# A change to a kernel

A Trainium2 kernel in raw Bass. Each change is traced through the code before it is run; then its result is given, and at the end why.

## The inputs

From the reference program:

~~~python
D_MODEL = 1024
BATCH = 1
SEQ = 256
DEPTH = 2
CHUNK = 64
EPS = 1e-6
HEAD_DIM = 64
ATTN_WIDTH = D_MODEL // 2
ATTN_HEADS = ATTN_WIDTH // HEAD_DIM
ROPE_DIM = HEAD_DIM // 4
ROPE_THETA = 500000.0
IDX_HEADS = 4
IDX_DIM = 64
IDX_SCALE = (IDX_DIM ** -0.5) * (IDX_HEADS ** -0.5)
TOPK_MAX = 256
QBLOCK = 64
CONV_WIDTH = D_MODEL // 2
CONV_GROUPS = 8
CONV_K = 3
N_BRANCH = 2
MLP_HIDDEN = 4 * D_MODEL
PROJ_SIZES = (ATTN_WIDTH, ATTN_WIDTH, ATTN_WIDTH, IDX_HEADS * IDX_DIM, IDX_DIM, IDX_HEADS,
              CONV_WIDTH, CONV_WIDTH, CONV_WIDTH, N_BRANCH * D_MODEL)
IN_COLS = sum(PROJ_SIZES)
DEPTH_2 = 1
N_HEADS_A = 8
N_KV_A = 2
GROUP_A = N_HEADS_A // N_KV_A
N_HEADS_B = 8
WINDOW = 128
WIN_BLOCK = 128
T5_BUCKETS = 32
T5_MAX_DIST = 128
GRID_W = 64
NA_ROWS = 8
NA_COLS = 16
PEER_HEADS = 8
PEER_KEYS = 128
N_EXPERTS = PEER_KEYS * PEER_KEYS
PEER_QDIM = 256
PEER_HALF = PEER_QDIM // 2
PEER_TOPK = 16
PEER_CHUNK = 128
NEG = -1e30
W_QA = N_HEADS_A * HEAD_DIM
def setup_inputs(seed=0):
    out = dict(first_inputs(seed))
    for name, value in second_inputs(seed + 1).items():
        if name != "x":
            out[name + "_2"] = value
    return out
def setup_inputs(seed=0):
    import zlib
    import numpy as np
    out = dict(_drawn_inputs(seed))
    spreads = {}
    factors = {'norm1_g_2': 4.387,
     'sink_a_2': 64.0,
     'out_norm_a_2': 58.667,
     'out_norm_b_2': 51.328,
     'final_g_2': 23.235,
     'norm2_g_2': 13.419}
    for name, (base, spread) in spreads.items():
        noise = np.random.default_rng([zlib.crc32(name.encode()), seed]).standard_normal(out[name].shape)
        drawn = base * np.exp(spread * noise) if base else spread * noise
        out[name] = __import__('jax').numpy.asarray(drawn.astype(out[name].dtype))
    for name, factor in factors.items():
        out[name] = (out[name] * factor).astype(out[name].dtype)
    return out
~~~

## The kernel

This version passes the check below. Parts that the changes do not touch are left out, as marked.

~~~python
import math
import numpy as np
from contextlib import ExitStack
import concourse.bass as bass
from concourse import mybir
F32 = mybir.dt.float32
F32R = mybir.dt.float32r
U32 = mybir.dt.uint32
ALU = mybir.AluOpType
ACT = mybir.ActivationFunctionType
AX = mybir.AxisListType
ENG = mybir.EngineType
P = 128
T, D = 256, 1024
NT, KD = T // P, D // P
LAYERS = 2
H, DH = 8, 64
W = H * DH
KW = W // P
# ... lines 20 to 25 left out
ROPE, ROPE_THETA = DH // 4, 500000.0
# ... lines 27 to 30 left out
PH, PK, PT = 8, 128, 16
# ... lines 32 to 38 left out
PIECE = 1024
RING = 4
# ... lines 41 to 49 left out
FIRST = PH * SEL_PIECES + RING
assert KH - 4 == ADA_PER_LAYER * KD + 4 and KD % ADA_RING == 0
class Line:
    def __init__(self, eng, sem):
        self.eng, self.sem, self.n, self.seen = eng, sem, 0, {}
    def wait(self, *marks):
        for mark in marks:
            if mark is None:
                continue
            sem, value = mark
            if isinstance(value, int):
                if self.seen.get(sem.name, 0) >= value:
                    continue
                self.seen[sem.name] = value
            self.eng.wait_ge(sem, value)
    def done(self, instruction):
        instruction.then_inc(self.sem, 1)
        self.n += 1
        return self.sem, self.n
    def go(self, marks, method, *args, **kw):
        self.wait(*marks)
        return self.done(method(*args, **kw))
    def restart(self):
        self.n, self.seen = 0, {}
def build(nc, stream, x_in, gains2, gain_cols, conv_w, w_ada, b_ada, c_cols, kept_in, rope_in, na_mask_in,
          t5_in, t5_hot, rpb_pad, sinks, sub_keys, gain_out, out):
    ctx = ExitStack()
    with ctx:
        def sb(c, name, shape, dt=F32):
            return c.enter_context(nc.sbuf_tensor(name, shape, dt))
        def sem(name):
            return ctx.enter_context(nc.semaphore(name))
# ... lines 82 to 87 left out
        w_hi = sb(ctx, "w_hi", [P, RING, PIECE], F32R)
        w_lo = sb(ctx, "w_lo", [P, RING, PIECE], F32R)
        u_hi = sb(ctx, "u_hi", [P, KD, T], F32R)
# ... lines 91 to 95 left out
        gains = kept[:, 2 * P + PT:].rearrange("p (g k) -> p g k", g=2 * LAYERS)
        first_gain = gains[:, 0, :]
        st = sb(ctx, "st", [P, 10, NT])
# ... lines 99 to 102 left out
        bank = [ctx.enter_context(nc.psum_tensor(f"bank{i}", [P, 512], F32)) for i in range(8)]
        landed = [sem(f"landed{i}") for i in range(RING)]
        s_hi = sem("s_hi")
        s_split = sem("s_split")
        s_used = sem("s_used")
# ... lines 108 to 111 left out
        s_t5, s_t5w, s_t5b, s_na, s_gain2, s_sink, s_naw, s_sk = (sem(n) for n in (
# ... lines 113 to 124 left out
        s_t5c = sem("s_t5c")
# ... lines 126 to 136 left out
        PE = Line(nc.tensor, sem("s_pe"))
        AC = Line(nc.scalar, sem("s_ac"))
        VE = Line(nc.vector, sem("s_ve"))
        lines = (PE, AC, VE)
        compute = bass.OrderedEngineSet([ENG.PE, ENG.Activation, ENG.DVE])
        V, S, M, G = nc.vector, nc.scalar, nc.tensor, nc.gpsimd
        at = {"piece": 0, "quads": 0}
        bank_marks = [[None, None], [None, None]]
        def dyn(k):
            return at["quads"] * k
        def split_hi(c):
            s = c % RING
            nc.scalar.wait_ge(landed[s], dyn(16) + 16 * (c // RING + 1))
            if c >= RING:
                nc.scalar.wait_ge(s_used, dyn(RING) + (c - RING + 1))
            nc.scalar.activation(w_hi[:, s, :], raw[:, s, :], ACT.Copy).then_inc(s_hi, 1)
        def split_lo(c):
            s = c % RING
            nc.vector.wait_ge(s_hi, dyn(RING) + (c + 1))
            nc.vector.tensor_tensor(w_lo[:, s, :], raw[:, s, :], w_hi[:, s, :].bitcast(F32),
                                    ALU.subtract).then_inc(s_split, 1)
        def split(c):
            split_hi(c)
            split_lo(c)
        def next_piece(last=False):
# ... lines 162 to 165 left out
            nc.tensor.wait_ge(s_split, dyn(RING) + (c + 1))
            return c % RING
        def used(instruction):
            instruction.then_inc(s_used, 1)
            return s_used, dyn(RING) + at["piece"]
        def mm3(o, lh, ll, rh, rl, start, stop):
            M.matmul(o, lh, rh, start=start, stop=False, skip_group_check=True)
            M.matmul(o, lh, rl, start=False, stop=False, skip_group_check=True)
            return M.matmul(o, ll, rh, start=False, stop=stop, skip_group_check=True)
        def piece_b(o, rhs_hi, rhs_lo, kt=KD, parts=1, last=False, ready=None):
            s = next_piece(last)
            for part in range(parts):
                for k in range(kt):
                    if ready is not None:
                        PE.wait(*ready[k])
                    col = (part * kt + k) * P
# ... lines 182 to 184 left out
        def two_pieces(outs, ready):
            slots = [next_piece(), next_piece()]
            n = dyn(RING) + at["piece"]
            for k in range(KD):
                PE.wait(*ready[k])
                w = slice(k * P, (k + 1) * P)
                for o, s in zip(outs, slots):
                    i = mm3(o, w_hi[:, s, w], w_lo[:, s, w], u_hi[:, k, :], u_lo[:, k, :], k == 0, k == KD - 1)
                    if k == KD - 1:
                        i.then_inc(s_used, 1)
            return (s_used, n - 1), (s_used, n)
        def piece_a(o, lhs, ks, width, first, final, banks=()):
            s = next_piece()
            for j, k in enumerate(ks):
                for tt in range(NT):
# ... lines 200 to 202 left out
                    for n in range(width // 512):
                        col = j * width + n * 512
# ... lines 205 to 216 left out
        norm_late, junk_mark, got_sums = [], [None], [None]
        free = {}
        def take(i):
            PE.wait(*free.get(i, ()))
        def keep_clock(b, n):
            for _ in range(n):
                M.matmul(bank[b][:, :], one_r[:, 0:1].to_broadcast([P, P]), one_r[:, 0:1].to_broadcast([P, 512]),
                         start=True, stop=True, skip_group_check=True)
        def transposes(b, sources, marks):
            take(b)
            PE.wait(*marks)
# ... lines 228 to 230 left out
        def split_bank(src, hi, lo, mark, extra=()):
            m = AC.go((mark, *extra), S.activation, hi, src, ACT.Copy)
            return VE.go((m, mark), V.tensor_tensor, lo, src, hi.bitcast(F32), ALU.subtract), m
        def root(ss, n, m, width=1):
            v, minus_half, y, t = (ss[:, j, 0:n] for j in (1, 2, 3, 4))
            guess = ROOT_GUESS + 0.5 * math.log2(width) * 2 ** 23
            m1 = VE.go((m,), V.tensor_scalar, y.bitcast(U32), v.bitcast(U32), -0.5, guess, ALU.mult, ALU.add)
            m = VE.go((m,), V.tensor_scalar, minus_half, v, -0.5 / width, None, ALU.mult)
            VE.wait(m1)
            marks = [m] * n
            for _ in range(3):
                for i in range(n):
                    c = slice(i, i + 1)
                    marks[i] = VE.go((marks[i],), V.scalar_tensor_tensor, t[:, c], y[:, c], minus_half[:, c], y[:, c],
                                     ALU.mult, ALU.mult)
                for i in range(n):
                    c = slice(i, i + 1)
                    marks[i] = VE.go((marks[i],), V.scalar_tensor_tensor, y[:, c], t[:, c], 1.5, y[:, c],
                                     ALU.add, ALU.mult)
            return marks[n - 1]
        def squares(src, junk, row, marks, tt):
            for n in range(2):
                cols = slice(n * 512, (n + 1) * 512)
                m = AC.go((marks[tt][n], junk_mark[0]), S.activation, junk, src[:, tt, cols], ACT.Square,
                          accum_out=st[:, row + n, tt:tt + 1])
                junk_mark[0] = m
            return m
        def token_roots(m):
            m = VE.go((m,), V.scalar_tensor_tensor, st[:, 1, :], st[:, 5, :], D * EPS, st[:, 6, :], ALU.add, ALU.add)
            return root(st, NT, m, D)
        def add_chunk(x, tt, n, scale=None):
            b = 2 * tt + n
            cols = x[:, tt, n * 512:(n + 1) * 512]
            if scale is None:
                m = VE.go((bank_marks[tt][n],), V.tensor_tensor, cols, cols, bank[b][:, :], ALU.add)
            else:
                m = VE.go((bank_marks[tt][n], scale[1]), V.scalar_tensor_tensor, cols, bank[b][:, :],
                          scale[0][:, tt:tt + 1], cols, ALU.mult, ALU.add)
            free[b] = (m,)
            return m
        def held_pieces(count, lhs, acc, steps, whole=False, ahead=True):
# ... lines 272 to 274 left out
            for tt in range(NT):
                for n in range(2):
                    cols = slice(n * 512, (n + 1) * 512)
                    for j in range(count):
                        if tt == n == 0 and j:
                            nc.tensor.wait_ge(s_split, dyn(RING) + (c + j + 1))
# ... lines 281 to 283 left out
                        if tt + n == NT:
                            i.then_inc(s_used, 1)
# ... lines 286 to 288 left out
        def added_and_turned(count, lhs, acc, x, gain, first_bank, scale=None):
            marks, turned, ready = [[None, None], [None, None]], {}, []
            turn_bank = (first_bank, 9 - first_bank, 6, 7, 0, 1, 2, 3)
            def turn(k, tt):
                if tt == 0:
                    take(turn_bank[k])
                PE.wait(marks[tt][k // 4], (s_kept, 16))
                i = M.transpose(bank[turn_bank[k]][:, tt * P:(tt + 1) * P], x[:, tt, k * P:(k + 1) * P], ident)
                if tt == NT - 1:
                    turned[k] = PE.done(i)
            def lower(k):
                src = bank[turn_bank[k]][:, 0:T]
                m1 = AC.go((turned[k],), S.activation, u_hi[:, k, :], src, ACT.Copy, scale=gain[:, k:k + 1])
                m = VE.go((m1, turned[k]), V.scalar_tensor_tensor, u_lo[:, k, :], src, gain[:, k:k + 1],
                          u_hi[:, k, :].bitcast(F32), ALU.mult, ALU.subtract)
                free[turn_bank[k]] = (m1, m)
                ready.append((m1, m))
            def steps():
                marks[0][0] = add_chunk(x, 0, 0, scale)
# ... lines 308 to 317 stand in the diff
            splits = held_pieces(count, lhs, acc, steps())
            for k in range(4):
                turn(k, 1)
            for k in range(4, 7):
                turn(k, 0)
            for k in range(4):
                lower(k)
            for k in range(4, 7):
                turn(k, 1)
            turn(7, 0)
            turn(7, 1)
            for k in range(4, KD):
# ... lines 330 to 337 stand in the diff
            return [[bank[0][:, :], bank[1][:, :]], [bank[2][:, :], bank[3][:, :]]]
        SAME_GROUP = [slice(h, h + 2) for h in range(0, H, 2)]
        SAME_PARITY = [slice(h, h + 3, 2) for h in (0, 1, 4, 5)]
        def attention(tt, nk, q, k, v, bias, bias_mark, buf, o, marks, pairs, sink=None):
            p, pt = buf["p"], buf["pt"]
            mx, nm, sm, ri, es = (buf["rows"][:, j, :] for j in range(5))
            for hp in range(H // 2):
                sbank = buf["score_banks"][hp]
                take(sbank)
                PE.wait(*marks)
                for e, h in enumerate(range(H)[pairs[hp]]):
                    i = M.matmul(bank[sbank][:, e * nk:(e + 1) * nk], q(h), k(h), start=True, stop=True,
                                 skip_group_check=True)
# ... lines 351 to 368 left out
            for h in range(H):
                m1 = AC.go((m,), S.activation, p[:, h, 0:nk], p[:, h, 0:nk], ACT.Exp,
                           bias=nm[:, h:h + 1], accum_out=sm[:, h:h + 1])
# ... lines 372 to 380 left out
            for kt in range(nk // P):
                for g in range(2):
# ... lines 383 to 386 left out
                    src = bank[b][:, :].rearrange("p (h n) -> p h n", h=4)
# ... lines 388 to 397 left out
            PE.wait(*buf["pt_marks"].values())
# ... lines 399 to 420 left out
        xn = sb(ph1, "xn", [P, NT, D])
# ... lines 422 to 429 left out
        gate1 = sb(ph1, "gate1", [P, D])
        gcol = sb(ph1, "gcol", [P, 2, KD])
        acol = sb(ph1, "acol", [P, 4, KD])
# ... lines 433 to 461 left out
        for tt in range(NT):
# ... lines 463 to 467 left out
        def load_piece(i, s):
            nc.sync.wait_ge(s_split, i * RING + (s + 1 - RING))
# ... lines 470 to 476 left out
        hot = buf["p"][0:DH, 0:2, :].rearrange("p a n -> p (a n)")
        t5 = buf["p"][0:DH, 2, 0:H]
        t5_row = buf["p"][0:H, 3:5, :].rearrange("p a n -> p (a n)")
        G.wait_ge(s_x[1], 16)
        G.dma_start(hot, t5_hot).then_inc(s_t5, 16)
        G.dma_start(t5, t5_in).then_inc(s_t5, 16)
# ... lines 483 to 487 left out
        G.wait_ge(s_t5c, 1)
        G.dma_start(t5_dram.rearrange("a (h n) -> (a h) n", h=H), t5_row).then_inc(s_t5w, 16)
        def after_piece(n):
            G.wait_ge(s_used, n)
# ... lines 492 to 511 left out
        def store_ada(g):
# ... lines 513 to 515 left out
            G.dma_start(ada_dram[g:g + 1, :], b_ada[g:g + 1, :], accum_op=ALU.add).then_inc(s_biased, 16)
# ... lines 517 to 525 left out
        x_marks = [[(s_x[tt], 16)] * 2 for tt in range(NT)]
        space_junk = work[:, :, :].rearrange("p a n -> p (a n)")
        ones = VE.go((), V.memset, one[:, :], 1.0)
        ones = VE.go((ones,), V.tensor_copy, one_r[:, :], one[:, :])
        PE.wait(ones)
        keep_clock(4, 20)
# ... lines 532 to 540 stand in the diff
            m = VE.go((m1, i, (s_kept, 16)), V.scalar_tensor_tensor, u_lo[:, k, :], bank[b][:, 0:T],
                      first_gain[:, k:k + 1], u_hi[:, k, :].bitcast(F32), ALU.mult, ALU.subtract)
            free[b] = (m1, m)
            u_ready.append((m1, m))
        for c in range(1, AHEAD):
            split(c)
        for tt in range(NT):
            got_sums[0] = squares(x, space_junk, 5, x_marks, tt)
        for layer in range(LAYERS):
            U = (u_hi, u_lo)
            got = {}
            def main_part():
# ... lines 553 to 585 left out
                for tt in range(NT):
                    mv = AC.go((m, got["rm"]), S.activation, v_sb[:, tt, :], bank[tt][:, :], ACT.Copy,
                               scale=rm[:, 0, tt:tt + 1])
# ... lines 589 to 632 left out
                def sigmoid_part(f, m):
                    got["gate"] = AC.go((m,), S.activation, gate[:, f:f + 2, :], gate[:, f:f + 2, :], ACT.Tanh,
                                        scale=0.5)
# ... lines 636 to 659 left out
            def rope_of(name, dst, f, parts, b):
                n = parts * T
                d = dst[:, :] if name == "ik" else dst[:, f:f + 2, :].rearrange("p a n -> p (a n)")
                PE.wait(got[name, f], (s_rope, 32))
                VE.wait((s_rope, 32))
# ... lines 665 to 674 left out
            def rope_of_ik():
                b = 6
                PE.wait(got["ik", 0], got["iw"], (s_rope, 32))
                VE.wait((s_rope, 32))
# ... lines 679 to 690 left out
            def side_part():
# ... lines 692 to 695 left out
                diag = score[:, 0, :].rearrange("p (t n) -> p t n", t=NT)
                for tt in range(NT):
                    m = VE.go((got["rm"],), V.tensor_scalar, diag[:, tt, :], ident, rm[:, 0, tt:tt + 1],
# ... lines 699 to 702 left out
                take(6)
                PE.wait(m)
                for tt in range(NT):
                    i = M.matmul(bank[6][:, tt * P:(tt + 1) * P], one[:, 0:1].to_broadcast([P, P]),
                                 diag[:, tt, :], start=True, stop=True, skip_group_check=True)
                t = PE.done(i)
                m = VE.go((t,), V.tensor_copy, R, bank[6][:, 0:T])
# ... lines 710 to 721 stand in the diff
                    i = M.transpose(bank[6][:, tt * 32:tt * 32 + 32], ikT[DH:DH + 32, tt * P:(tt + 1) * P],
                                    ident[DH:DH + 32, DH:DH + 32])
                t = got["iw"] = PE.done(i)
                for tt in range(NT):
                    iw_m = VE.go((t, got["rm"]), V.tensor_scalar, iw[:, tt, :],
                                 bank[6][:, tt * 32:tt * 32 + IH], rm[:, 1, tt:tt + 1],
                                 DH ** -0.5 * IH ** -0.5, ALU.mult, ALU.mult)
                free[6] = (iw_m,)
# ... lines 730 to 733 left out
                for tt in range(NT):
                    nk = (tt + 1) * P
                    PE.wait(got["iq", 0, "r"], got["ik", 0, "r"])
                    b = (2, 3)
                    for h in range(IH):
# ... lines 739 to 742 left out
                        i = M.matmul(bank[bb][:, (h // 2) * nk:(h // 2 + 1) * nk],
                                     iqT[r0:r0 + DH, h // 2, tt * P:(tt + 1) * P],
                                     ikT[r0:r0 + DH, 0:nk], start=True, stop=True,
                                     skip_group_check=True)
# ... lines 747 to 749 left out
                    for h in range(IH):
                        src = bank[b[h % 2]][:, (h // 2) * nk:(h // 2 + 1) * nk]
# ... lines 752 to 754 left out
                        if h:
                            m = VE.go((m,), V.tensor_tensor, sc, sc, work[:, 0, 0:nk], ALU.add)
                    free[b[0]] = free[b[1]] = (m,)
                    yield
                    m = VE.go((m,), V.memset, score[0:CHUNK, tt, nk - CHUNK:nk], OUT_OF_BLOCK)
                    src = sc
                    for r in range(TOPK // 8):
                        m = VE.go((m,), V.max, top8[:, :], src)
                        dst = work[:, r % 2, 0:nk]
                        m = VE.go((m,), V.match_replace, dst, top8[:, :], src, TAKEN)
                        src = dst
                        if r % 4 == 3 or tt and r % 2:
                            yield
                    bs = sbias[:, tt, 0:nk]
# ... lines 769 to 774 stand in the diff
                rope_of("k", kT, 2, 2, 6)
                yield
                rope_of("q", qT, 0, 2, 7)
                yield
                rope_of("q", qT, 2, 2, 6)
                yield
                VE.wait((s_t5w, 16))
                ready = [got[n, f, "r"] for n in "qk" for f in (0, 2)] + [got["v"]]
# ... lines 783 to 803 left out
            PE.wait(*got["o"], *got["y"])
            merged, u_marks = [], []
            def split_merged(g):
                src = cc[:, g % 2, :].rearrange("p (a n) -> p a n", a=2)
# ... lines 808 to 813 left out
            for g in range(KD // 2):
# ... lines 815 to 823 left out
                m = VE.go((ma, got["gate"], got.get(("cc", e))), V.scalar_tensor_tensor, cc[:, e, :],
                          g0, 1.0, bank[pb][:, :], ALU.add, ALU.mult)
                free[pb] = (m,)
                m1 = VE.go((mc,), V.scalar_tensor_tensor, rot[:, e, :], g1, 1.0, bank[pc][:, :],
                           ALU.add, ALU.mult)
                free[pc] = (m1,)
                m = VE.go((m, m1), V.tensor_tensor, cc[:, e, :], cc[:, e, :], rot[:, e, :], ALU.add)
                merged.append(m)
                if g:
                    split_merged(g - 1)
            split_merged(KD // 2 - 1)
            acc = acc_banks()
            held = 2
            for k in range(KD - held):
# ... lines 838 to 850 stand in the diff
                if not first:
                    nc.scalar.wait_ge(s_act, (tile - 2) * 3 + 3)
                nc.scalar.activation(relu[:, q, :], bank[4 + q][:, 0:T], ACT.Relu).then_inc(s_relu, 1)
                nc.vector.wait_ge(s_relu, tile + 1)
                nc.vector.tensor_tensor(relu[:, q, :], relu[:, q, :], bank[4 + q][:, 0:T],
                                        ALU.mult).then_inc(s_act, 1)
                nc.vector.wait_ge(s_act, tile * 3 + 1)
                if not first and own is None:
                    nc.vector.wait_ge(s_used, m[1] + 1)
# ... lines 860 to 862 left out
            def down(q, tile, first):
# ... lines 864 to 871 left out
            def ada_piece(g, k):
# ... lines 873 to 880 left out
                else:
                    nc.vector.wait_ge(s_ada, n)
                    nc.vector.scalar_tensor_tensor(total, ada_raw[:, k % ADA_RING, :], c_act[:, k:k + 1], total,
                                                   ALU.mult, ALU.add).then_inc(s_ada, 1)
            def ada_split(g):
# ... lines 886 to 888 left out
                nc.scalar.activation(ada_hi, total, ACT.Copy).then_inc(s_ahi, 1)
                nc.vector.wait_ge(s_ahi, n + 1)
                nc.vector.tensor_tensor(ada_lo, total, ada_hi.bitcast(F32), ALU.subtract).then_inc(s_alo, 1)
            def ada_sum(g):
# ... lines 893 to 895 left out
                for half in range(2):
                    cols = slice(half * 512, (half + 1) * 512)
                    M.matmul(bank[6 + half][:, :], ones, ada_hi[:, cols], start=True, stop=False,
                             skip_group_check=True)
                    i = M.matmul(bank[6 + half][:, :], ones, ada_lo[:, cols], start=False, stop=True,
                                 skip_group_check=True)
                i.then_inc(s_asum, 1)
                nc.scalar.wait_ge(s_asum, n + 1)
                nc.scalar.wait_ge(s_free, n + 1)
                for half in range(2):
                    i = nc.scalar.activation(ada_row[:, half * 512:(half + 1) * 512], bank[6 + half][0:1, :],
                                             ACT.Copy)
                i.then_inc(s_row, 1)
# ... lines 909 to 914 stand in the diff
            up(0, tile0 + 2)
            acc = acc_banks()
            down(0, tile0, True)
            up(1, tile0 + 3)
            take(6), take(7)
# ... lines 920 to 922 left out
            with nc.Fori(0, ADA_PER_LAYER, engines=compute) as g:
                at["quads"], at["piece"] = quads + g * (2 * KD // RING), base
# ... lines 925 to 939 left out
            if layer < LAYERS - 1:
                down(1, tile0 + KH - 3, False)
            nc.tensor.wait_ge(s_act, (tile0 + KH) * 3)
            for b in (4, 5):
                free[b] = ((s_act, (layer + 1) * KH * 3),)
            for b in (6, 7):
                free[b] = ((s_row, (layer + 1) * ADA_PER_LAYER),)
            last_tiles = [(a_hi, a_lo, 1), (o_hi, o_lo, 0), (o_hi, o_lo, 1)]
            if layer < LAYERS - 1:
                last_tiles.pop(0)
            last_downs = (len(last_tiles), lambda j, tt: [a[:, last_tiles[j][2], tt * P:(tt + 1) * P] for a in last_tiles[j][0:2]],
# ... lines 951 to 957 stand in the diff
        mx_hi, mx_lo = sb(ph1b, "mx_hi", [P, KD, T], F32R), sb(ph1b, "mx_lo", [P, KD, T], F32R)
        p2 = sb(ph1b, "p2", [P, H, T])
        bias_a, bias_b = sb(ph1b, "bias_a", [P, H, BIAS_W]), sb(ph1b, "bias_b", [P, H, BIAS_W])
        na_mask = sb(ph1b, "na_mask", [P, GRID_W])
        sink = sb(ph1b, "sink", [P, H])
        ob_sb = sb(ph1b, "ob_sb", [P, NT, W])
        rows2 = sb(ph1b, "rows2", [P, 5, H])
# ... lines 965 to 967 left out
        hT = sb(ph1b, "hT", [P, 4, T])
# ... lines 969 to 979 left out
        def load_column(j, g, done):
            G.dma_start(acol[:, j, :], ada_dram[g:g + 1, :].rearrange("a (k p) -> p (a k)", p=P),
                        allow_slow_non_contiguous=True).then_inc(done, 16)
# ... lines 983 to 1002 left out
        G.dma_start(gate1[:, :], ada_dram[2:3, :].partition_broadcast(P).rearrange(
# ... lines 1004 to 1007 left out
        got = {}
        def column_scale(j, side):
            return VE.go((side, (s_gain2, 32)), V.scalar_tensor_tensor, acol[:, 2 * j + 1, :],
                         acol[:, 2 * j + 1, :], 1.0, gcol[:, j, :], ALU.add, ALU.mult)
        diag = space[:, 3, 0:NT * P].rearrange("p (t n) -> p t n", t=NT)
# ... lines 1013 to 1055 stand in the diff
        scaled = column_scale(0, ada_norm1)
        x_marks, g_marks = [[None, None], [None, None]], [[None, None], [None, None]]
        def sum_of(tt, n):
            cols = slice(n * 512, (n + 1) * 512)
            x_marks[tt][n] = add_chunk(x, tt, n, mlp_scale)
            g_marks[tt][n] = VE.go((x_marks[tt][n], (s_gain2, 32)), V.tensor_tensor, xn[:, tt, cols],
                                   x[:, tt, cols], gains_b[:, 0, cols], ALU.mult)
        def sums():
            for tt in range(NT):
                for n in range(2):
                    sum_of(tt, n)
                    square_of(x, 5, x_marks, tt, n)
# ... lines 1068 to 1070 left out
        def square_of(src, row, marks, tt, n):
            cols = slice(n * 512, (n + 1) * 512)
            junk_mark[0] = AC.go((marks[tt][n], junk_mark[0]), S.activation, space_lo[0], src[:, tt, cols], ACT.Square,
                                 accum_out=st[:, row + n, tt:tt + 1])
            return junk_mark[0]
        splits = held_pieces(*last_downs, sums())
        take(5)
        keep_clock(5, 25)
        m = VE.go((g_marks[1][1],), V.scalar_tensor_tensor, space_lo[1], xn[:, 1, 512:], 1.0, xn[:, 1, 512:],
                  ALU.mult, ALU.mult, accum_out=st[:, 8, 1:2])
        VE.wait(m, junk_mark[0])
        m1 = VE.go((m,), V.tensor_tensor, st[:, 0, :], st[:, 5, :], st[:, 6, :], ALU.add)
        m = VE.go((m,), V.tensor_tensor, st[:, 9, :], st[:, 7, :], st[:, 8, :], ALU.add)
        m1 = VE.go((m1,), V.tensor_scalar, st2[:, 1, :], st[:, 0, :], 1.0 / D, EPS, ALU.mult, ALU.add)
# ... lines 1085 to 1094 stand in the diff
            got["r1", tt] = VE.go((r, *g_marks[tt]), V.scalar_tensor_tensor, x[:, tt, :], x[:, tt, :],
                                  st2[:, 3, tt:tt + 1], gains_b[:, 0, :], ALU.mult, ALU.mult)
        def masked(n):
            c = BIAS_W // GRID_W
            bb = bias_b[:, 2 * n:2 * n + 2, :].rearrange("p h (q c) -> p (h q) c", c=GRID_W)
            got["bias_b"] = VE.go(((s_na, 16 * (1 + 2 * H)),), V.tensor_tensor, bb, bb,
                                  na_mask[:, :].unsqueeze(1).to_broadcast([P, 2 * c, GRID_W]), ALU.add)
        bufs = [{**buf, "score_banks": (0, 1), "turn_banks": (6, 0)},
                {"p": p2, "pt": xn[:, :, :].rearrange("p t (h n) -> p t h n", h=H), "rows": rows2,
                 "score_banks": (2, 3), "turn_banks": (7, 2)}]
        def unit(tt, kind, q, k, v, bias, bias_mark, o, ready, order, turn_banks, out_bank, limit=None):
# ... lines 1106 to 1108 left out
            for hp, heads in enumerate(order):
                sbank = own["score_banks"][hp % 2]
                take(sbank)
                PE.wait(*(got[name] for name in ready[hp]))
                for e, h in enumerate(range(H)[heads]):
                    i = M.matmul(bank[sbank][:, e * T:(e + 1) * T], q(h), k(h), start=True, stop=True,
                                 skip_group_check=True)
# ... lines 1116 to 1130 left out
            for h in range(H):
                m1 = AC.go((m,), S.activation, p[:, h, :], p[:, h, :], ACT.Exp, bias=nm[:, h:h + 1],
                           accum_out=sm[:, h:h + 1])
# ... lines 1134 to 1142 left out
            marks = []
            for kt in range(NT):
                for g in range(2):
# ... lines 1146 to 1148 left out
                    src = bank[b][:, :].rearrange("p (h n) -> p h n", h=4)
# ... lines 1150 to 1159 left out
            PE.wait(*marks, got[("vat", "vb")[kind]])
# ... lines 1161 to 1172 left out
            got["squares", kind, tt] = AC.go((m,), S.activation, junk[:, tt, :], o, ACT.Square,
                                             accum_out=sst[:, kind, 0, tt:tt + 1])
# ... lines 1175 to 1205 left out
        def turned_va():
            take(7)
            PE.wait(got["va"])
# ... lines 1209 to 1257 left out
        def branch_scales(kind, tiles):
            marks = [got["squares", kind, tt] for tt in range(NT)[tiles]]
# ... lines 1260 to 1264 left out
        def out_part(s, k, tt, n):
            rows, cols = slice(tt * P, (tt + 1) * P), slice(n * 512, (n + 1) * 512)
            return mm3(bank[2 * tt + n][:, :], mx_hi[:, k, rows], mx_lo[:, k, rows], w_hi[:, s, cols], w_lo[:, s, cols],
                       k == 0, k == KD - 1)
        def add_out(tt, n):
            cols = slice(n * 512, (n + 1) * 512)
            b = 2 * tt + n
            m = VE.go((got["out", tt, n], ada_rest, got.get(("hT", n))), V.tensor_tensor, added[:, n, :], bank[b][:, :],
                      gate1[:, cols], ALU.mult)
            free[b] = (m,)
# ... lines 1275 to 1281 stand in the diff
                  10: (a1, a0), 11: (a1, a0), 12: (a1, b0), 13: (a0, a1), 14: (a0, a1, b0), 15: (b1, b0),
                  16: (b1,), 17: (b0, b1)}
        for n, _ in enumerate(main):
            if n == 5:
                turned_va()
            if n < 4:
                masked(n)
            if n == 4:
                r1_mark = root(st2, NT, mean_mark)
# ... lines 1291 to 1299 left out
        for tt in range(NT):
            PE.wait(*got["mixed", 0, tt])
# ... lines 1302 to 1310 left out
        for n in range(2):
            out_part(s, KW - 1, 0, n)
        next(b0)
        next(b1)
        for n in range(2):
            i = out_part(s, KW - 1, 1, n)
        used(i)
        branch_scales(1, slice(0, 1))
        next(b0)
        next(b1)
# ... lines 1321 to 1328 stand in the diff
        PE.wait(*got["mixed", 1, 0])
        for j in range(KW):
            M.wait_ge(s_split, dyn(RING) + (c + j + 1))
            i = out_part(slot[j], KW + j, 0, 0)
        got["out", 0, 0] = PE.done(i)
        add_out(0, 0)
# ... lines 1335 to 1343 stand in the diff
                i = out_part(slot[j], KW + j, 1, n)
            i.then_inc(s_used, 1)
        at["piece"] = c + KW
        split_hi(c + KW)
        split_lo(c + KW)
        for n in range(2):
            for j in range(KW // 2, KW):
                i = out_part(slot[j], KW + j, 1, n)
                if n:
                    i.then_inc(s_used, 1)
            got["out", 1, n] = (s_used, dyn(RING) + (c + KW)) if n else PE.done(i)
# ... lines 1355 to 1367 stand in the diff
        sel = sb(ctx, "sel", [P, 3, T])
        GROUP = 4
        rows_a = sb(ctx, "rows_a", [P, 2, GROUP, P])
        fresh = sb(ctx, "fresh", [P, 2, T])
        rows_b = [a[:, :, :].rearrange("p a (e n) -> p (a e) n", n=P) for a in (a_hi, a_lo)]
# ... lines 1373 to 1389 left out
        AC.wait((s_park, 16))
        VE.wait((s_park, 16))
# ... lines 1392 to 1405 left out
        PE.wait(m, (s_sk, 16))
# ... lines 1407 to 1418 left out
        VE.wait(m)
# ... lines 1420 to 1427 left out
        def top16(rows_of, m):
            m0 = [m] * len(rows_of)
            for r in range(2):
                half = slice(8 * r, 8 * r + 8)
# ... lines 1432 to 1498 left out
        def weigh():
# ... lines 1500 to 1509 left out
            PE.wait(m)
# ... lines 1511 to 1524 left out
        AC.wait(scores_read)
        weave(ups2(), weigh())
        AC.wait(got["sel"])
        VE.wait(got["sel"])
# ... lines 1529 to 1547 left out
        def maps(g):
            q = g % 2
            M.wait_ge(s_eq, 2 * g + 2)
            M.wait_ge(s_hs, g + 1)
            if g >= 2:
                M.wait_ge(s_m, g - 1)
                M.wait_ge(s_kept_g, g - 1)
# ... lines 1555 to 1560 left out
        def keep(g, n):
            S.wait_ge(s_g, g + 1)
            S.activation(by_tile[:, n:PK, tokens(g)], map_of(g, slice(n, PK)), ACT.Copy).then_inc(s_kept_g, 1)
        def apply(g, n):
# ... lines 1565 to 1567 left out
            V.tensor_tensor(zt, zt, map_of(g, slice(0, n)), ALU.mult).then_inc(s_m, 1)
        def up_into_maps(step, tile, kept_groups, new):
            q, cut = tile % 2, T - GROUP * kept_groups
            M.wait_ge(s_z, tile + 1)
# ... lines 1572 to 1591 left out
        for step in range(steps):
            tile, ready = FIRST + step, mapped
# ... lines 1594 to 1613 left out
        M.wait_ge(s_z, PK + 1)
# ... lines 1615 to 1623 left out
        def weighted(q, tile, read, hi=a_hi, lo=a_lo):
            zj = Z[:, bass.ds(tile * T, T)]
            if read is not None:
                S.wait_ge(s_used, read)
            S.activation(hi[:, q, :], zj, ACT.Copy).then_inc(s_ah, 1)
            V.wait_ge(s_ah, tile + 1)
            V.tensor_tensor(lo[:, q, :], zj, hi[:, q, :].bitcast(F32), ALU.subtract).then_inc(s_al, 1)
        def expert_down(q, tile, first=False, last=False):
            weighted(1 - q, tile + 1, dyn(RING) + at["piece"])
            s = next_piece()
            M.wait_ge(s_al, tile + 1)
# ... lines 1635 to 1652 left out
        S.wait_ge(s_used, N_PIECES - PK // 2)
# ... lines 1654 to 1664 left out
        M.wait_ge(s_al, PK)
        VE.wait((s_back, 48))
        marks, done = [[None, None], [None, None]], {}
        spare = Z[:, (2 * NT + 2) * D:(2 * NT + 2) * D + 512]
        def ends():
            for tt in range(NT):
                for n in range(2):
# ... lines 1672 to 1675 left out
                    done["squares"] = AC.go((m, done.get("squares")), S.activation, spare, xr[:, tt, cols], ACT.Square,
                                            accum_out=st[:, 5 + n, tt:tt + 1])
# ... lines 1678 to 1685 left out
        for tt in range(NT):
            for n in range(2):
                cols = slice(n * 512, (n + 1) * 512)
                if n:
                    m1 = AC.go((m, marks[tt][n]), S.activation, yo[:, tt, cols], yo[:, tt, cols], ACT.Copy,
                               scale=st[:, 3, tt:tt + 1])
# ... lines 1692 to 1737 left out
def rope_table():
    half = ROPE // 2
# ... lines 1740 to 1754 left out
def t5_table_of_distance():
    rel = np.arange(T5_W) - (T - 1)
    half, exact = T5_BUCKETS // 2, T5_BUCKETS // 4
# ... lines 1758 to 1762 left out
    hot = np.zeros((DH, T5_W), np.float32)
    inside = n <= WINDOW
    hot[bucket[inside], np.arange(T5_W)[inside]] = 1.0
# ... lines 1766 to 1772 left out
def kernel(**inputs):
# ... lines 1774 to 1776 left out
    t5 = np.zeros((DH, H), np.float32)
# ... lines 1778 to 1809 left out
~~~

## The check

Each version is built for the chip and then run in the instruction-level simulator with its race detector on. The run must end, and the outputs must be finite and agree with the reference within bounds. A version can fail by a data race, a semaphore race, a deadlock, NaN or inf, wrong values, a read of memory that it has not written, or a refusal by the build. The simulator fills memory that was never written with NaN and refuses most reads of bytes that still belong to an earlier tile.

## Change 1, to the kernel above

~~~diff
--- before.py
+++ after.py
@@ -308,10 +308,10 @@
                 yield
                 marks[0][1] = add_chunk(x, 0, 1, scale)
                 squares(x, space_junk, 5, marks, 0)
+                yield
+                marks[1][0] = add_chunk(x, 1, 0, scale)
                 for k in range(4):
                     turn(k, 0)
-                yield
-                marks[1][0] = add_chunk(x, 1, 0, scale)
                 yield
                 marks[1][1] = add_chunk(x, 1, 1, scale)
                 yield
@@ -330,8 +330,7 @@
                 lower(k)
             for c in splits:
                 split(c)
-            got_sums[0] = squares(x, space_junk, 5, marks, 1)
-            return ready
+            return ready, marks
         def acc_banks():
             for b in range(4):
                 take(b)
@@ -532,9 +531,7 @@
         split_hi(0)
         split_lo(0)
         u_ready = []
-        for k, b in enumerate((0, 1, 2, 3, 5, 6, 7, 0)):
-            if k == KD - 1:
-                keep_clock(4, 2)
+        for k, b in enumerate((5, 0, 1, 2, 3, 6, 7, 4)):
             i = transposes(b, [x[:, tt, k * P:(k + 1) * P] for tt in range(NT)], (*x_marks[0], *x_marks[1], (s_kept, 16)))
             m1 = AC.go((i, (s_kept, 16)), S.activation, u_hi[:, k, :], bank[b][:, 0:T], ACT.Copy,
                        scale=first_gain[:, k:k + 1])
@@ -710,12 +707,6 @@
                 got["R"] = VE.go((m,), V.tensor_tensor, R2, R, R, ALU.mult)
                 free[6] = (m,)
                 yield
-                if layer == 0:
-                    take(7)
-                    t = PE.go(((s_t5, 32),), M.matmul, bank[7][0:H, :], t5, hot, start=True, stop=True)
-                    V.wait_ge(*t)
-                    V.tensor_copy(t5_row, bank[7][0:H, :]).then_inc(s_t5c, 1)
-                    free[7] = ((s_t5c, 1),)
                 take(6)
                 PE.wait(got["iwT"])
                 for tt in range(NT):
@@ -769,6 +760,12 @@
                     m = VE.go((m,), V.tensor_tensor, bs, src, sc, ALU.not_equal)
                     m = VE.go((m,), V.tensor_scalar, bs, bs, -1.0, BIG, ALU.add, ALU.mult)
                     got["bias", tt] = m
+                    if tt == layer == 0:
+                        take(7)
+                        t = PE.go(((s_t5, 32),), M.matmul, bank[7][0:H, :], t5, hot, start=True, stop=True)
+                        V.wait_ge(*t)
+                        V.tensor_copy(t5_row, bank[7][0:H, :]).then_inc(s_t5c, 1)
+                        free[7] = ((s_t5c, 1),)
                     yield
                 rope_of("k", kT, 0, 2, 7)
                 yield
@@ -838,13 +835,14 @@
                 PE.wait(*u_marks[k // 2])
                 piece_a(acc, U, (k,), D, k == 0, False)
             PE.wait(*u_marks[-1], *u_marks[-2])
-            u_ready = added_and_turned(
+            u_ready, x_sums = added_and_turned(
                 held, lambda j, tt: [u[:, KD - held + j, tt * P:(tt + 1) * P] for u in U], acc, x,
                 gains[:, LAYERS + layer, :], 4)
-            take(4), take(5)
             def up(q, tile, first=False, own=None):
                 hi, lo = own or (a_hi[:, q, :], a_lo[:, q, :])
-                if not first:
+                if first:
+                    take(4 + q)
+                else:
                     nc.tensor.wait_ge(s_act, (tile - 2) * 3 + 1)
                 m = piece_b([bank[4 + q][:, 0:T]], *U, ready=u_ready if first and q == 0 else None)
                 nc.scalar.wait_ge(*m)
@@ -909,6 +907,7 @@
             tile0 = layer * KH
             up(0, tile0 + 0, True)
             up(1, tile0 + 1, True)
+            got_sums[0] = squares(x, space_junk, 5, x_sums, 1)
             m = token_roots(got_sums[0])
             m = VE.go((m,), V.tensor_tensor, rm[:, 3, :], st[:, 3, :], st[:, 3, :], ALU.mult)
             mlp_scale = (rm[:, 3, :], m)
@@ -951,7 +950,8 @@
                           acc)
             nc.scalar.wait_ge(s_free, (layer + 1) * ADA_PER_LAYER + 1)
             if layer < LAYERS - 1:
-                u_ready = added_and_turned(*last_downs, x, gains[:, layer + 1, :], 5, mlp_scale)
+                u_ready, x_sums = added_and_turned(*last_downs, x, gains[:, layer + 1, :], 5, mlp_scale)
+                got_sums[0] = squares(x, space_junk, 5, x_sums, 1)
                 assert at["piece"] == (layer + 1) * N_LAYER
         ph1a.close()
         ph1b = ph1.enter_context(ExitStack())
@@ -1013,43 +1013,42 @@
         def diagonals(r):
             for tt in range(NT):
                 m = VE.go((r, (s_kept, 16)), V.tensor_scalar, diag[:, tt, :], ident, st[:, 3, tt:tt + 1], None, ALU.mult)
-            return m
+                got["diag", tt] = m
         def modulated_to_u(src, marks, scaled, j, on_act):
             ready, late, marks_b = [], [], []
             VE.wait(scaled)
             def lower_tile(k, m, m1):
                 ready.append((m1, VE.go((m, m1), V.tensor_tensor, u_lo[:, k, :], hT[:, k % 4, :],
                                         u_hi[:, k, :].bitcast(F32), ALU.subtract)))
-            PE.wait(*marks)
             turned = []
-            for g, b in enumerate((6, 7, 0, 1)):
-                take(b)
-                for e in range(2):
-                    k = 2 * g + e
-                    for tt in range(NT):
-                        i = M.matmul(bank[b][:, e * T + tt * P:e * T + (tt + 1) * P], src[:, tt, k * P:(k + 1) * P],
-                                     diag[:, tt, :], start=True, stop=True, skip_group_check=True)
-                    turned.append(PE.done(i))
-            for g, b in enumerate((6, 7, 0, 1)):
-                i = turned[2 * g + 1]
-                for e in range(2):
-                    k = 2 * g + e
-                    old = ready[k - 4] if k >= 4 else ()
-                    if e == on_act:
-                        m = AC.go((i, scaled, *old, *marks_b), S.activation, hT[:, k % 4, :],
-                                  bank[b][:, e * T:(e + 1) * T],
-                                  ACT.Identity, bias=acol[:, 2 * j, k:k + 1], scale=acol[:, 2 * j + 1, k:k + 1])
-                    else:
-                        m = VE.go((i, *old, *marks_b), V.tensor_scalar, hT[:, k % 4, :],
-                                  bank[b][:, e * T:(e + 1) * T], acol[:, 2 * j + 1, k:k + 1],
-                                  acol[:, 2 * j, k:k + 1], ALU.mult, ALU.add)
-                    m1 = AC.go((m,), S.activation, u_hi[:, k, :], hT[:, k % 4, :], ACT.Copy)
+            place = [(6, 0), (7, 0), (0, 0), (1, 0), (2, 0), (2, T), (3, 0), (3, T)]
+            for k, (b, col) in enumerate(place):
+                if col == 0:
+                    take(b)
+                for tt in range(NT):
+                    PE.wait(got["diag", tt], *marks[tt])
+                    i = M.matmul(bank[b][:, col + tt * P:col + (tt + 1) * P], src[:, tt, k * P:(k + 1) * P],
+                                 diag[:, tt, :], start=True, stop=True, skip_group_check=True)
+                turned.append(PE.done(i))
+            for k, (b, col) in enumerate(place):
+                i = turned[k] if k < 4 else turned[k // 2 * 2 + 1]
+                old = ready[k - 4] if k >= 4 else ()
+                tile = bank[b][:, col:col + T]
+                if k % 2 == on_act:
+                    m = AC.go((i, scaled, *old, *marks_b), S.activation, hT[:, k % 4, :], tile,
+                              ACT.Identity, bias=acol[:, 2 * j, k:k + 1], scale=acol[:, 2 * j + 1, k:k + 1])
+                else:
+                    m = VE.go((i, *old, *marks_b), V.tensor_scalar, hT[:, k % 4, :], tile,
+                              acol[:, 2 * j + 1, k:k + 1], acol[:, 2 * j, k:k + 1], ALU.mult, ALU.add)
+                m1 = AC.go((m,), S.activation, u_hi[:, k, :], hT[:, k % 4, :], ACT.Copy)
+                if k >= 4 and col == 0:
                     marks_b.append(m)
-                    late.append((k, m, m1))
-                    if len(late) > 1:
-                        lower_tile(*late.pop(0))
-                free[b] = tuple(marks_b)
-                marks_b.clear()
+                else:
+                    free[b] = (m, *marks_b)
+                    marks_b.clear()
+                late.append((k, m, m1))
+                if len(late) > 1:
+                    lower_tile(*late.pop(0))
             lower_tile(*late.pop(0))
             return ready
         space_lo = [space[:, 0, 0:512], space[:, 2, 0:512]]
@@ -1085,10 +1084,11 @@
         m = VE.go((m,), V.tensor_scalar, st[:, 4, :], st[:, 9, :], 1.0 / D, None, ALU.mult)
         m = VE.go((m, m1), V.scalar_tensor_tensor, st[:, 1, :], st2[:, 1, :], EPS, st[:, 4, :],
                   ALU.mult, ALU.add)
-        m, mean_mark = diagonals(root(st, NT, m)), m1
+        mean_mark = m1
+        diagonals(root(st, NT, m))
         split_hi(splits[0]), split_hi(splits[1])
         split_lo(splits[0])
-        h_ready = modulated_to_u(xn, (m, *g_marks[0], *g_marks[1]), scaled, 0, 0)
+        h_ready = modulated_to_u(xn, g_marks, scaled, 0, 0)
         split_lo(splits[1])
         U = (u_hi, u_lo)
         def own_scale(tt, r):
@@ -1275,7 +1275,6 @@
             m = VE.go((m, got["r1", tt]), V.tensor_tensor, x[:, tt, cols], x[:, tt, cols], added[:, n, :], ALU.add)
             got["hT", n] = m
             x_marks[tt][n] = m
-            square_of(x, 5, x_marks, tt, n)
         added = hT[:, :, :].rearrange("p (n a) m -> p n (a m)", n=2)
         main, a0, a1, b0, b1 = project(), unit_a(0), unit_a(1), unit_b(0), unit_b(1)
         beside = {3: (a0,), 4: (a1,), 5: (a0,), 6: (a1, a0), 7: (a0, a1), 8: (a1,), 9: (a0,),
@@ -1321,8 +1320,9 @@
         run(b0)
         c = at["piece"]
         slot = [(c + j) % RING for j in range(KW)]
-        split(c + KW - 1)
+        split_hi(c + KW - 1)
         next(b1)
+        split_lo(c + KW - 1)
         scaled = column_scale(1, ada_rest)
         branch_scales(1, slice(1, 2))
         next(b1)
@@ -1335,9 +1335,11 @@
         for j in range(KW):
             if j == KW // 2:
                 run(b1)
+                square_of(x, 5, x_marks, 0, 0)
             i = out_part(slot[j], KW + j, 0, 1)
         got["out", 0, 1] = PE.done(i)
         add_out(0, 1)
+        square_of(x, 5, x_marks, 0, 1)
         PE.wait(*got["mixed", 1, 1])
         for j in range(KW // 2):
             for n in range(2):
@@ -1355,13 +1357,14 @@
             if not n:
                 split_hi(c + KW + 1)
             add_out(1, n)
+            square_of(x, 5, x_marks, 1, n)
         take(5)
         keep_clock(5, 20)
+        diagonals(token_roots(junk_mark[0]))
         split_lo(c + KW + 1)
-        m = diagonals(token_roots(junk_mark[0]))
         S.dma_start(x_dram.rearrange("t p d -> p t d"), x[:, :, :]).then_inc(s_park, 16)
         split_hi(c + KW + 2)
-        h2_ready = modulated_to_u(x, (m, *x_marks[0], *x_marks[1]), scaled, 1, 1)
+        h2_ready = modulated_to_u(x, x_marks, scaled, 1, 1)
         split_lo(c + KW + 2)
         ph1.close()
         Z = sb(ctx, "Z", [P, PK * T])
~~~

### Trace

1. Hunks in diff order.
 - `steps()`: `turn(k, 0)` for k 0..3 moves past a `yield` and past `add_chunk(x, 1, 0)`; banks `turn_bank[0:4]`.
 - End of `added_and_turned`: the `squares(..., 1)` call goes; it returns `ready, marks`.
 - First transposes: bank order (5,0,1,2,3,6,7,4); `keep_clock(4, 2)` removed.
 - `side_part`: the T5 matmul (bank 7, `s_t5`, `s_t5c`, `hot`, `t5`, `t5_row`) moves behind the tt = 0 bias.
 - `up`: `take(4 + q)` inside the first calls.
 - `squares(x, space_junk, 5, x_sums, 1)` after two `up` calls, and after the layer-end call.
 - `diagonals` stores `got["diag", tt]`; `modulated_to_u` uses banks 6,7,0,1 for k 0..3 and 2,3 for k 4..7.
 - `split_lo(c + KW - 1)` after `next(b1)`; `square_of` leaves `add_out` for three call sites; `diagonals` before `split_lo(c + KW + 1)`.

2. `steps()`. Does `add_chunk(x, 1, 0)` now run before its bank mark is set? It followed the yield after `squares(x, space_junk, 5, marks, 0)` before, and still does; the number of yields is the same. `bank_marks[1][0]` is therefore as fresh as before. `turn(k, 0)` waits on `marks[0][k // 4]`, that is `marks[0][0]` for k 0..3, set by the first step. Its banks are `first_bank`, `9 - first_bank`, 6, 7, and the accumulators are 0..3, so turning between held matmuls touches no open group. `turn(k, 1)` still comes after `held_pieces`. Closed.

3. Return value. Three uses exist: the `u_ready, x_sums = added_and_turned(...)` in the merge, the layer-end one, and none printed elsewhere; both unpack two. `marks[1][0]` and `marks[1][1]` are filled by the steps inside the same function.

4. Delayed squares. `token_roots(got_sums[0])` reads `st` rows 5 and 6 on VE. The mark is an AC count from the tt = 1 call, larger than that of tt = 0, so one wait covers both on a strict FIFO ScalarE. `x` is next written by `add_chunk` with `mlp_scale`, which waits on `scale[1]`, a descendant of that mark. The layer-end call feeds the next `side_part`, issued afterwards. The ACT waits in `up` depend on PE and DVE work that needs no square, so no cycle arises. Could the junk, `work`, share bytes with the MLP buffers that `up` fills? The allocation lines are left out; `work[:, :, :]` is only seen as its own name. Nothing printed shows an overlap.

5. `up`. `take(4 + q)` runs in `up(0, ., True)` and `up(1, ., True)`; banks 4 and 5 are `turn_bank[0:2]` with `first_bank` 4, so `free[4]`, `free[5]` hold their `lower` marks. Both waits precede the matmuls in `piece_b`. For q = 1, `ready=None` holds because PE waited on all eight in q = 0. Closed.

6. First transposes. Bank 4 receives twenty `keep_clock` matmuls, then for k = 7 the transposes. Both are TensorE writes, and the PSUM page of the Trainium skill has matmuls start and complete in program order; both are full-height operands, so the row-tile exception does not enter. The transposes overwrite. Every bank is used once, so no intra-loop free is needed; `free[b] = (m1, m)` is set for 4 as well. Would `main_part` omit `take(4)`? Its lines are left out, but layer 1 enters it after `added_and_turned(..., 5, ...)`, whose turn banks are 5, 4, 6, 7, 0..3, so bank 4 also then carries a pending read. Same body, same need; that makes a missing wait unlikely.

7. T5 block. `tt == layer == 0` means tt = 0 and layer = 0: one execution, and `s_t5c` still reaches 1 once. `take(7)` precedes the matmul; `V.wait_ge(*t)` precedes the copy; `free[7]` is set on `s_t5c`. Next printed user of bank 7 in this generator is `rope_of("k", kT, 0, 2, 7)`, after it. `VE.wait((s_t5w, 16))` is later still, so the store wait does not precede the increment.
 Does the GpSimd queue now block something needed earlier? `G.wait_ge(s_t5c, 1)` stops that queue until the copy. What follows directly, the `t5_dram` store, now comes later. Before the new place, the code needs `(s_rope, 32)`, `s_kept` and the weight pieces; pieces are on `nc.sync`. Where `s_rope` is raised is left out, so this part stays open, though no printed load behind the wait is needed before the copy.
 Do `hot` and `t5`, in `buf["p"]`, survive until then? The printed lines between use `score`, `work`, `sbias`, `top8`, `iw`; `p` is written by `attention`, which comes after the ropes. Closed on printed lines.

8. `diagonals` and `got`. `got = {}` stands before both definitions in ph1b, and `diagonals(...)` is called before each `modulated_to_u`, so `got["diag", tt]` exists. The second call rewrites `diag`; does PE still read it? In the first call DVE waited on `turned[7]` at k = 7 (`on_act` 0 gives odd k to DVE), so all PE reads are done before DVE goes on. Closed.

9. `modulated_to_u`, by hand.
 - PE, k = 0: `take(6)`, then tt = 0 after `got["diag", 0]` and `marks[0]`, tt = 1 after its own. k = 4: `take(2)`, columns 0..255; k = 5: columns 256..511 = T + tt·128 + 128 ends at 512. k = 6, 7 likewise in bank 3.
 - Readers, k = 0..3: `turned[k]`, one tile per bank, `free[b] = (m,)`. k = 4: `turned[5]`, so PE has finished bank 2; `marks_b = [m4]`. k = 5: waits m4, so ACT and DVE never read bank 2 together; `free[2] = (m5, m4)`. k = 6 and 7: `turned[7]`, the same.
 - `old = ready[k - 4]`: at k = 4, `late` has popped 0, 1, 2; at k = 7, 0..5. Index valid, and `hT[:, k % 4]` is released by both its readers.
 - Who frees banks 2 and 3 on entry? First call: `add_chunk` sets `free[2]`, `free[3]` in `sums()`. Second: `add_out(1, n)`. `take` covers them.
 - Who uses 2 and 3 next? Units take their score banks. `project` and the code after `ph1.close()` are left out; a use without `take` cannot be excluded.

10. Second call, `hT` as `added`. ACT writes `hT[:, 1]` at k = 1 after `turned[1]`, whose tt = 1 matmul waited on `*x_marks[1]`, and PE had waited on `x_marks[0]`; these marks follow the last DVE reads of `added`. Closed.

11. `square_of` sites: (0,0) after `run(b1)`, (0,1) after `add_out(0, 1)`, (1, n) after `add_out(1, n)`. All four pairs appear once, each after its `x_marks` entry is set. `token_roots(junk_mark[0])` takes the last. `S.dma_start(x_dram...)` follows these on the ACT queue, whose waits covered all four `x_marks`; the data stored is final. The junk `space_lo[0]` is `space[:, 0, 0:512]`, `diag` is `space[:, 3, ...]`, so they are apart; `run(b1)` now precedes the first square.

12. Splits. `split_hi(c + KW - 1)`, `next(b1)`, `split_lo(c + KW - 1)`: DVE order of `s_split` stays ascending, and PE waits for `c + j + 1` only later. `diagonals` ahead of `split_lo(c + KW + 1)` waits on ACT squares whose inputs are already issued; piece c + KW + 2 loads after split c + KW − 2, done. No cycle.

13. Weighing. No fault follows from the printed lines. The riskiest new access is the use of banks 2 and 3 in `modulated_to_u`, closed on entry by `take(b)` and between the two readers by `*marks_b`. What remains are unseen users of banks 2 and 3, the GpSimd queue behind `s_t5c`, and the sharing of `work`. The forecast is a pass.

Verdict before the run: it passes the check (chance of passing: 79 in 100).

### Result

The version passed the check. It also gave the right result on a Trainium2 chip.

## Why change 1 passed

A near version failed with a data race:

~~~text
PsumBankConflict: PSUM bank conflict (core 0): DVE READ(bank3) and the earlier PE WRITE(bank3) both use PSUM bank 3, partitions 0-31, and nothing orders them: the earlier instruction is PE instruction #5844 and engine DVE is only synchronized with PE instructions through #5838.
Prior Instruction I-9222 :  PE Matmult out=[dt.float32@bank3_set+256:[[512, 128], [1, 256]]] in=[dt.float32r@w_hi_set+3840:[[4096, 128], [1, 256]], dt.float32r@mx_lo_set+1920:[[2048, 128], [1, 128]]] start_tensor_calc=False stop_tensor_calc=True tile_size=(128, 128) tile_position=(0, 0)  update:S[s_used]++1
[cut]
~~~

From that version to this one (the hunks that bear on the fault; 2 others are left out):

~~~diff
--- before.py
+++ after.py
@@ -1021,34 +1021,33 @@
                 ready.append((m1, VE.go((m, m1), V.tensor_tensor, u_lo[:, k, :], hT[:, k % 4, :],
                                         u_hi[:, k, :].bitcast(F32), ALU.subtract)))
-            PE.wait(*marks)
             turned = []
-            for g, b in enumerate((6, 7, 0, 1)):
-                take(b)
-                for e in range(2):
-                    k = 2 * g + e
-                    for tt in range(NT):
-                        i = M.matmul(bank[b][:, e * T + tt * P:e * T + (tt + 1) * P], src[:, tt, k * P:(k + 1) * P],
-                                     diag[:, tt, :], start=True, stop=True, skip_group_check=True)
-                    turned.append(PE.done(i))
-            for g, b in enumerate((6, 7, 0, 1)):
-                i = turned[2 * g + 1]
-                for e in range(2):
-                    k = 2 * g + e
-                    old = ready[k - 4] if k >= 4 else ()
-                    if e == on_act:
-                        m = AC.go((i, scaled, *old, *marks_b), S.activation, hT[:, k % 4, :],
-                                  bank[b][:, e * T:(e + 1) * T],
-                                  ACT.Identity, bias=acol[:, 2 * j, k:k + 1], scale=acol[:, 2 * j + 1, k:k + 1])
-                    else:
-                        m = VE.go((i, *old, *marks_b), V.tensor_scalar, hT[:, k % 4, :],
-                                  bank[b][:, e * T:(e + 1) * T], acol[:, 2 * j + 1, k:k + 1],
-                                  acol[:, 2 * j, k:k + 1], ALU.mult, ALU.add)
-                    m1 = AC.go((m,), S.activation, u_hi[:, k, :], hT[:, k % 4, :], ACT.Copy)
+            place = [(6, 0), (7, 0), (0, 0), (1, 0), (2, 0), (2, T), (3, 0), (3, T)]
+            for k, (b, col) in enumerate(place):
+                if col == 0:
+                    take(b)
+                for tt in range(NT):
+                    PE.wait(got["diag", tt], *marks[tt])
+                    i = M.matmul(bank[b][:, col + tt * P:col + (tt + 1) * P], src[:, tt, k * P:(k + 1) * P],
+                                 diag[:, tt, :], start=True, stop=True, skip_group_check=True)
+                turned.append(PE.done(i))
+            for k, (b, col) in enumerate(place):
+                i = turned[k] if k < 4 else turned[k // 2 * 2 + 1]
+                old = ready[k - 4] if k >= 4 else ()
+                tile = bank[b][:, col:col + T]
+                if k % 2 == on_act:
+                    m = AC.go((i, scaled, *old, *marks_b), S.activation, hT[:, k % 4, :], tile,
+                              ACT.Identity, bias=acol[:, 2 * j, k:k + 1], scale=acol[:, 2 * j + 1, k:k + 1])
+                else:
+                    m = VE.go((i, *old, *marks_b), V.tensor_scalar, hT[:, k % 4, :], tile,
+                              acol[:, 2 * j + 1, k:k + 1], acol[:, 2 * j, k:k + 1], ALU.mult, ALU.add)
+                m1 = AC.go((m,), S.activation, u_hi[:, k, :], hT[:, k % 4, :], ACT.Copy)
+                if k >= 4 and col == 0:
                     marks_b.append(m)
-                    late.append((k, m, m1))
-                    if len(late) > 1:
-                        lower_tile(*late.pop(0))
-                free[b] = tuple(marks_b)
-                marks_b.clear()
+                else:
+                    free[b] = (m, *marks_b)
+                    marks_b.clear()
+                late.append((k, m, m1))
+                if len(late) > 1:
+                    lower_tile(*late.pop(0))
             lower_tile(*late.pop(0))
             return ready
@@ -1349,34 +1349,21 @@
         split_hi(c + KW)
         split_lo(c + KW)
-        for j in range(KW // 2, KW):
-            i = out_part(slot[j], KW + j, 1, 0)
-        got["out", 1, 0] = PE.done(i)
-        split_hi(c + KW + 1)
-        add_out(1, 0)
-        square_of(x, 5, x_marks, 1, 0)
-        halves = [slice(512 + e * T, 512 + (e + 1) * T) for e in range(2)]
-        for e, cols in enumerate(halves):
+        for n in range(2):
             for j in range(KW // 2, KW):
-                k, s = KW + j, slot[j]
-                i = mm3(bank[3][:, e * T:(e + 1) * T], mx_hi[:, k, P:2 * P], mx_lo[:, k, P:2 * P], w_hi[:, s, cols],
-                        w_lo[:, s, cols], False, k == KD - 1)
-                if e:
+                i = out_part(slot[j], KW + j, 1, n)
+                if n:
                     i.then_inc(s_used, 1)
-            t = (s_used, dyn(RING) + (c + KW)) if e else PE.done(i)
-            half = added[:, 1, e * T:(e + 1) * T]
-            m = VE.go((t, got["hT", 1]), V.tensor_tensor, half, bank[3][:, e * T:(e + 1) * T], gate1[:, cols], ALU.mult)
-            free[3] = (m,)
-            m = VE.go((m, got["r1", 1]), V.tensor_tensor, x[:, 1, cols], x[:, 1, cols], half, ALU.add)
-            x_marks[1][1] = m
-            junk_mark[0] = AC.go((m, junk_mark[0]), S.activation, space_lo[0][:, 0:T], x[:, 1, cols], ACT.Square,
-                                 accum_out=st[:, 6 + 2 * e, 1:2])
+            got["out", 1, n] = (s_used, dyn(RING) + (c + KW)) if n else PE.done(i)
+            if not n:
+                split_hi(c + KW + 1)
+            add_out(1, n)
+            square_of(x, 5, x_marks, 1, n)
         take(5)
-        keep_clock(5, 17)
-        m = VE.go((junk_mark[0],), V.tensor_tensor, st[:, 6, 1:2], st[:, 6, 1:2], st[:, 8, 1:2], ALU.add)
-        m = diagonals(token_roots(m))
+        keep_clock(5, 20)
+        diagonals(token_roots(junk_mark[0]))
         split_lo(c + KW + 1)
         S.dma_start(x_dram.rearrange("t p d -> p t d"), x[:, :, :]).then_inc(s_park, 16)
         split_hi(c + KW + 2)
-        h2_ready = modulated_to_u(x, (m, *x_marks[0], *x_marks[1]), scaled, 1, 1)
+        h2_ready = modulated_to_u(x, x_marks, scaled, 1, 1)
         split_lo(c + KW + 2)
         ph1.close()
~~~

The place most easily broken is one PSUM bank split into two column ranges. `place` puts k 4 and 5 in bank 2, and k 6 and 7 in bank 3. A reader of the first half that waits only for its own matmuls would meet TensorE writing the other half. `i = turned[k] if k < 4 else turned[k // 2 * 2 + 1]` prevents it: k 4 and 5 wait for `turned[5]`, k 6 and 7 for `turned[7]`. `*marks_b` then keeps ACT and DVE apart in that bank.

The near version broke this in the output projection. Its e = 0 half took `t = PE.done(i)`, and DVE read `bank[3][:, e * T:(e + 1) * T]` while PE filled columns from 256. The message fits: the write at `bank3_set+256` is #5844, and DVE knows PE only through #5838. The six between are two `mm3` calls of three for e = 1. The DVE read is likely the e = 0 multiply, since the message prints only the PE side. Here bank 3 is read whole, after `(s_used, dyn(RING) + (c + KW))`.

The rule comes from the message (bank and partitions, not address) and agrees with the Trainium skill's PSUM page, where disjoint columns of one bank and quadrant still collide.

The trace in hindsight. The forecast was right. Step 9 decided it: it followed `turned[5]`, `turned[7]` and `marks_b` through banks 2 and 3, the same hazard the near version hit. Step 11 placed the squares after `add_out`, but did not examine the whole-bank wait on bank 3 there.

Step 3 is false in "Three uses exist": the code prints two calls of `added_and_turned`, in the merge and at the layer end; both unpack two values.

Steps 4, 6, 7 and 9 rested partly on left-out lines: the allocation of `work`, a `take(4)` in `main_part`, the raising of `s_rope`, and later users of banks 2 and 3. The pass, in the simulator and on the chip, settles these doubts for this version.

To carry over. When a change packs two tiles into one PSUM bank, or reads a bank in halves, check that each reader is ordered against every TensorE write to the same bank and quadrant, not just to its own columns, and that readers on two engines are ordered.
